# A change to a kernel

A Trainium2 kernel in raw Bass. Each change is traced through the code before it is run; then its result is given, and at the end why.

## The inputs

From the reference program:

~~~python
D_MODEL = 1024
BATCH = 1
SEQ = 512
DEPTH = 2
DEC_BATCH = 8
DEC_SEQ = 16
PAST_LEN = 256
CHUNK = 64
N_HEADS = 8
N_KV_HEADS = 2
HEAD_DIM = 64
GQA_GROUP = N_HEADS // N_KV_HEADS
ATT_WIDTH = N_HEADS * HEAD_DIM
KV_WIDTH = N_KV_HEADS * HEAD_DIM
IDX_HEADS = 8
IDX_DIM = 32
TOPK_MAX = 256
Q_BLOCK = 128
SGU_GROUPS = 4
SGU_CHUNK = 128
SGU_WIDTH = 512
SGU_GDIM = SGU_WIDTH // SGU_GROUPS
N_GROUPS = 4
EXP_PER_GROUP = 8
EXP_TOPK = 2
EXP_HIDDEN = 128
ROPE_THETA = 10000.0
EPS = 1e-6
IN_SPLITS = (ATT_WIDTH, KV_WIDTH, KV_WIDTH, IDX_HEADS * IDX_DIM, IDX_DIM, IDX_HEADS, SGU_WIDTH, SGU_WIDTH, D_MODEL, D_MODEL)
IN_OFFSETS = tuple(int(o) for o in np.cumsum(IN_SPLITS)[:-1])
IN_COLS = int(sum(IN_SPLITS))
kernel_name = 'hybrid_dsa_sgu_hmoe_stream_step'
_drawn_inputs = setup_inputs
def setup_inputs(seed: int = 0) -> dict:
    key = jax.random.key(seed)
    ks = jax.random.split(key, 23)
    def nrm(k, shape, scale):
        return scale * jax.random.normal(k, shape, jnp.float32)
    L, D = DEPTH, D_MODEL
    return {
        'x_prompt': nrm(ks[0], (BATCH, SEQ, D), 1.0),
        'x_sample': nrm(ks[1], (DEC_BATCH, DEC_SEQ, D), 1.0),
        'cache_k': nrm(ks[2], (L, DEC_BATCH, PAST_LEN, N_KV_HEADS, HEAD_DIM), 1.0),
        'cache_v': nrm(ks[3], (L, DEC_BATCH, PAST_LEN, N_KV_HEADS, HEAD_DIM), 1.0),
        'cache_kidx': nrm(ks[4], (L, DEC_BATCH, PAST_LEN, IDX_DIM), 1.0),
        'norm1': 1.0 + nrm(ks[5], (L, D), 0.02),
        'w_in': nrm(ks[6], (L, D, IN_COLS), D ** -0.5),
        'sgu_ln_g': 1.0 + nrm(ks[7], (L, SGU_WIDTH), 0.02),
        'sgu_ln_b': nrm(ks[8], (L, SGU_WIDTH), 0.02),
        'sgu_w': nrm(ks[9], (L, SGU_GROUPS, SGU_CHUNK, SGU_CHUNK), SGU_CHUNK ** -0.5),
        'sgu_b': 1.0 + nrm(ks[10], (L, SGU_GROUPS, SGU_CHUNK), 0.1),
        'w_pa': nrm(ks[11], (L, ATT_WIDTH, D), ATT_WIDTH ** -0.5),
        'w_pb': nrm(ks[12], (L, SGU_WIDTH, D), SGU_WIDTH ** -0.5),
        'w_out': nrm(ks[13], (L, D, D), D ** -0.5),
        'norm2': 1.0 + nrm(ks[14], (L, D), 0.02),
        'w_rg': nrm(ks[15], (L, D, N_GROUPS), D ** -0.5),
        'b_rg': nrm(ks[16], (L, N_GROUPS), 0.01),
        'w_re': nrm(ks[17], (L, D, N_GROUPS * EXP_PER_GROUP), D ** -0.5),
        'b_re': nrm(ks[18], (L, N_GROUPS * EXP_PER_GROUP), 0.01),
        'w_eg': nrm(ks[19], (L, N_GROUPS, EXP_PER_GROUP, D, EXP_HIDDEN), D ** -0.5),
        'w_eu': nrm(ks[20], (L, N_GROUPS, EXP_PER_GROUP, D, EXP_HIDDEN), D ** -0.5),
        'w_ed': nrm(ks[21], (L, N_GROUPS, EXP_PER_GROUP, EXP_HIDDEN, D), EXP_HIDDEN ** -0.5),
        'final_norm': 1.0 + nrm(ks[22], (D,), 0.02),
    }
def setup_inputs(seed=0):
    import zlib
    import numpy as np
    out = dict(_drawn_inputs(seed))
    spreads = {}
    factors = {'sgu_ln_b': 2.982, 'b_rg': 2.946, 'final_norm': 2.816}
    for name, (base, spread) in spreads.items():
        noise = np.random.default_rng([zlib.crc32(name.encode()), seed]).standard_normal(out[name].shape)
        drawn = base * np.exp(spread * noise) if base else spread * noise
        out[name] = jnp.asarray(drawn.astype(out[name].dtype))
    for name, factor in factors.items():
        out[name] = (out[name] * factor).astype(out[name].dtype)
    return out
~~~

## The kernel

This version passes the check below. Parts that the changes do not touch are left out, as marked.

~~~python
from contextlib import ExitStack
import numpy as np
import concourse.bass as bass
from concourse import mybir
F32, I32, U32 = mybir.dt.float32, mybir.dt.int32, mybir.dt.uint32
ALU = mybir.AluOpType
ACT = mybir.ActivationFunctionType
AX = mybir.AxisListType
P = 128
DEPTH, D = 2, 1024
SEQ, STREAMS, FRAMES, PAST = 512, 8, 16, 256
PT = SEQ // P
NT = PT + 1
ROWS = NT * P
KD = D // P
HEADS, KV, HD = 8, 2, 64
GQ = HEADS // KV
IH, ID = 8, 32
# ... lines 19 to 22 left out
ATT_SCALE = HD ** -0.5
COLS = 4136
K0, V0, QI0, KI0, WI0 = 512, 640, 768, 1024, 1056
QKV_W = 1064
KW = (QKV_W - K0) // 2
SK0 = (0, QI0)
Q_REP = 272
U0, VS0, GA0, GB0 = 1064, 1576, 2088, 3112
BLK = 512
TOPK_P, TOPK_S = 128, 68
KEYS = [P * (t + 1) for t in range(PT)] + [PAST + FRAMES]
MB_AT = [sum(KEYS[:t]) for t in range(NT)]
MB_W = sum(KEYS)
NEG = -3.3e38
SEL = -3.4e38
OFF = -1e30
SLOTS = 4
# ... lines 40 to 53 left out
YBUF = 2
AT_TABLE = 1220
AT_OVER = AT_TABLE + 2 * COLS_T
# ... lines 57 to 89 stand in the diff
    ctx = ExitStack()
    with ctx:
        def sb(name, shape):
# ... lines 93 to 98 left out
        qkv = sb("qkv", [P, NT, QKV_W])
        uv = sb("uv", [P, 2, NT, BLK])
        ring = sb("ring", [P, SLOTS, SLOT_W])
# ... lines 102 to 104 left out
        kt = sb("kt", [P, SEQ])
        scr = sb("scr", [P, 2048])
# ... lines 107 to 110 left out
        pair = sb("pair", [P, 4, P])
        own = sb("own", [P, STREAMS])
# ... lines 113 to 120 left out
        more = sb("more", [P, 4096])
        counted = sb("counted", [P, (ALWAYS + 2 * REST) * (EXPERTS + 1)])
        ss, rs = stat[:, 0:5], stat[:, 5:10]
        mx, nmx, den, rden = (stat[:, 60 + PBUF * i:60 + PBUF * (i + 1)] for i in range(4))
        moments = stat[:, 18:28].rearrange("p (t c) -> p t c", c=2)
        lrs = stat[:, 28:33]
# ... lines 127 to 131 left out
        kit = att[:, :, :].rearrange("p a b -> p (a b)")[:, 1024:1536]
        kis = att[:, :, :].rearrange("p a b -> p (a b)")[:, 1536:1536 + 2 * KEYS[PT]].rearrange(
            "p (s k) -> p s k", s=2)
# ... lines 135 to 147 stand in the diff
        relu_b = [scr[:, 512 * i:512 * i + 512] for i in range(4)]
        ln_g, ln_b = (ring[:, SU % SLOTS, 2048 + 512 * i:2560 + 512 * i] for i in range(2))
        xn = [scr[:, 0:1024], scr[:, 1024:2048]]
        sgw_t = [scr[:, 0:512].rearrange("p (g i) -> p g i", g=SG),
                 scr[:, 512:1024].rearrange("p (g i) -> p g i", g=SG)]
# ... lines 153 to 183 left out
        before = scr[:, 1728:1856]
# ... lines 185 to 210 left out
        banks = [ctx.enter_context(nc.psum_tensor(f"bank{i}", [P, BLK], F32)) for i in range(8)]
# ... lines 212 to 225 left out
        x_over, y_over = sem("x_over"), sem("y_over")
        params, ln_loaded, wr_loaded = sem("params"), sem("ln_loaded"), sem("wr_loaded")
        kv_out, sguv_out = sem("kv_out"), sem("sguv_out")
# ... lines 229 to 235 stand in the diff
                 "sw_psum sw_done sg_psum sg_used sgt_psum sgt_done mg_gate mg_proj mg_sig mg_done "
# ... lines 237 to 243 stand in the diff
         sw_psum, sw_done, sg_psum, sg_used, sgt_psum, sgt_done, mg_gate, mg_proj, mg_sig, mg_done,
         mt_psum, mt_done, xo_psum, xo_done, r_psum, r_exp, r_sub, gu_psum, silu_done, h_done,
         xd_out, chosen_ready, count_psum, experts_known, onehot_ready, table_psum, table_ready,
         xin_psum, xin_ready, ht_psum, ht_ready, turn, over_free, over_sent, over_w, y_ready, y_psum, dve_chain, act_chain) = made = [sem(n) for n in names]
# ... lines 248 to 251 left out
        assert [s.num - first.num for s in layer_sems] == list(range(len(layer_sems)))
# ... lines 253 to 263 left out
        def next_layer(eng, key):
            eng.drain().then_inc(arrived, 1)
# ... lines 266 to 282 left out
        def _(sp):
# ... lines 284 to 289 left out
            with sp.Fori(0, DEPTH) as L:
# ... lines 291 to 308 left out
                for u in range(16):
# ... lines 310 to 337 left out
                    elif u == VCU:
                        for hf in range(2):
                            load(u, at(u)[:, 1024 * hf:1024 * hf + 1024].rearrange("p (n c) -> p n c", n=8),
                                 a["cache_v"][L].rearrange("b (t p) g d -> p (b t) (g d)", p=P)[:, 8 * hf:8 * hf + 8, :])
                    elif u == SU:
                        load(u, at(u)[:, 0:512].rearrange("p (g j) -> p g j", g=SG),
                             a["sgu_w"][L].rearrange("g i j -> i g j"))
                    elif u in GAU:
                        cols(u, GA0 + BLK * GAU.index(u))
                    elif u in GBU:
                        cols(u, GB0 + BLK * GBU.index(u))
                    elif u in PABU:
                        c0 = BLK * PABU.index(u)
                        for g in range(KV):
                            load(u, at(u)[64 * g:64 * g + 64, 0:2048].rearrange("p (j c) -> p j c", j=GQ),
# ... lines 353 to 360 left out
                for e, done in ((3, 13), (4, 14), (5, 14), (6, 15), (7, 15), (8, 16)):
                    sp.wait_ge(unit_done, done)
                    expert(e, EXPERTS * L + e)
                for t in range(NT):
                    sp.wait_ge(xn_ready, NT + t + 1)
                    sp.dma_start(xd[t * P:(t + 1) * P, :], xn2[t]).then_inc(xd_out, 16)
                sp.wait_ge(r_psum, 1)
                expert(9, EXPERTS * L + 9)
                def two_experts(b, rows):
                    sp.wait_ge(gu_psum, b - PLACES // 2 + 1)
# ... lines 371 to 406 left out
        def _(pool):
            def power(dst, src, scale, ready, n, out_sem, w=NT):
                pool.wait_ge(ready, n)
                pool.tensor_scalar(dst, src, scale, EPS, ALU.mult, ALU.add).then_inc(s_pool, 1)
                pool.wait_ge(s_pool, 1)
                pool.sem_clear(s_pool)
                pool.tensor_tensor(dst, dst, half[:, 0:w], ALU.pow).then_inc(out_sem, 1)
# ... lines 414 to 445 left out
            with pool.Fori(0, DEPTH) as L:
# ... lines 447 to 449 left out
                for b in range(STREAMS):
                    q = slice(FRAMES * b, FRAMES * (b + 1))
                    pool.dma_start(sbias[q, 1, :], a["sgu_b"][L][:, 0:FRAMES].rearrange("g i -> i g")).then_inc(params, 16)
                    pool.dma_start(corner[q, :, :], a["sgu_w"][L][:, 0:FRAMES, 0:FRAMES].rearrange("g i j -> i g j")).then_inc(params, 16)
                for t in range(NT):
                    pool.wait_ge(turned_idx, t + 1)
# ... lines 456 to 459 left out
                    pool.tensor_copy(dst.rearrange("p (c d) -> p c d", c=4),
                                     over(qkv[:, t, KI0:KI0 + ID], 4, 1, [P, 4, ID])).then_inc(rep_done, 1)
                for t in range(NT):
                    pool.wait_ge(rope_done, t + 1)
                    for c0, w, n in ((K0, P, 0), (V0, P, 1), (KI0, ID, 2)):
# ... lines 465 to 469 left out
                            dst = dst.rearrange("b t d -> (b t) d") if n == 2 else dst.rearrange("b t g d -> (b t) (g d)")
                        pool.dma_start(dst, qkv[:, t, c0:c0 + w]).then_inc(kv_out, 16)
# ... lines 472 to 502 stand in the diff
                pool.wait_ge(s_psum, NAU)
                pool.dma_start(wr[:, :, 0:NG], a["w_rg"][L].rearrange("(p k) c -> p k c", k=KD)).then_inc(wr_loaded, 16)
                pool.dma_start(wr[:, :, NG:], a["w_re"][L].rearrange("(p k) c -> p k c", k=KD)).then_inc(wr_loaded, 16)
# ... lines 506 to 543 left out
        def _(pe):
            pe.wait_ge(s_ident, 1)
            idm = ident[:, :]
# ... lines 547 to 557 left out
            with pe.Fori(0, DEPTH) as L:
                def unit(u):
                    return ring[:, u % SLOTS, :]
                def wait_unit(u):
                    pe.wait_ge(slot[u % SLOTS], landed(u))
# ... lines 563 to 570 left out
                def proj_job(n):
                    u, t = PROJ_JOBS[n]
                    if t == 0:
                        wait_unit(u)
                    if u == KU:
                        pe.wait_ge(xt_done, 2 * t + 2)
                    if n >= 4:
                        pe.wait_ge(proj_free, n - 3)
                    mm = project(u, t, banks[4 + n % 4][:, 0:width(u)], width(u))
                    mm.then_inc(proj_psum, 1)
                    if t == NT - 1 and u != IU:
                        pe.drain().then_inc(unit_done, 1)
                def fill(n):
                    job, k0, k1 = FILL_AT[n]
                    u, t = PROJ_JOBS[job]
                    if k0 == 0:
                        if t == 0:
                            wait_unit(u)
                        pe.wait_ge(proj_free, job)
                    rhs = unit(u).rearrange("p (k c) -> p k c", k=KD)
                    for k in range(k0, k1):
                        mm = pe.matmul(banks[7][:, :], xt[:, k, t * P:(t + 1) * P], rhs[:, k, :],
                                       start=(k == 0), stop=(k == KD - 1))
                    if k1 == KD:
                        mm.then_inc(proj_psum, 1)
                        if t == NT - 1:
                            pe.drain().then_inc(unit_done, 1)
# ... lines 598 to 644 left out
                for j in range(2):
                    pe.wait_ge(idx_relu, 2 * IH - 3 + j)
# ... lines 647 to 655 left out
                pe.wait_ge(idx_relu, IH * len(IDX_TILES))
                pe.wait_ge(rope_done, PT)
                for t in range(PT):
                    mm = pe.transpose(banks[0][:, t * P:(t + 1) * P], qkv[:, t, K0:K0 + P], idm)
                mm.then_inc(qk_psum, 1)
                for j in range(GQ):
                    for t in range(PT):
# ... lines 663 to 679 stand in the diff
                                mm = pe.transpose(out[:, 256 * s + 128 * h:256 * s + 128 * h + 128],
# ... lines 681 to 748 stand in the diff
                                mm = pe.matmul(o4[:, :, q0:q0 + FRAMES], vc[:, b, h, r],
# ... lines 750 to 770 stand in the diff
                    if m == 0:
                        src = unit(SU)[:, 0:512]
                    else:
                        src = unit(SU)[:, 1024:1536]
# ... lines 775 to 777 left out
                pe.drain().then_inc(unit_done, 1)
                pe.wait_ge(sw_done, 2)
                for t in range(NT):
                    pe.wait_ge(ln_done, 2 * NT + t + 1)
# ... lines 782 to 787 left out
                pe.wait_ge(o_done, NT)
# ... lines 789 to 943 left out
        def _(act):
            def squares(t, junk, done):
                act.activation(junk, x[:, t, :], ACT.Square, accum_out=ss[:, t:t + 1]).then_inc(done, 1)
            def rows(phase, t):
                if phase == 0 and t >= 2:
                    act.wait_ge(xt_psum, 2 * (t - 1))
                act.activation(xn2[t] if phase else xn[t % 2], x[:, t, :], ACT.Copy,
                               scale=rs[:, t:t + 1]).then_inc(xn_ready, 1)
# ... lines 952 to 955 left out
            with act.Fori(0, DEPTH) as L:
                for t in range(NT):
                    rows(0, t)
                def proj_out(n):
                    u, t = PROJ_JOBS[n]
                    act.wait_ge(proj_psum, n + 1)
                    b = banks[4 + n % 4 if n < DENSE_JOBS else 7]
                    if u == QU:
                        ins = act.activation(qkv[:, t, 0:BLK].rearrange("p (j g d) -> p g j d", g=KV, j=GQ),
                                             b[:, :].rearrange("p (g j d) -> p g j d", g=KV, j=GQ), ACT.Copy)
                    elif u == KU:
# ... lines 967 to 974 stand in the diff
                act.wait_ge(kx_psum, 1)
                act.activation(kis[:, :, 0:PAST], banks[0][:, :].rearrange("p (s k) -> p s k", s=2), ACT.Copy).then_inc(kx_done, 1)
                proj_out(2 * NT)
                for i, dst in enumerate((kit, qit[:, 0, :], qit[:, 1, :])):
                    act.wait_ge(kx_psum, i + 2)
                    act.activation(dst, banks[1 + i][:, :], ACT.Copy).then_inc(kx_done, 1)
                act.wait_ge(kx_psum, 5)
                for c in range(4):
                    r = slice(ID * c, ID * c + ID)
                    src = banks[0][r, 0:P].rearrange("p (s q) -> p s q", s=2)[:, :, FRAMES * c:FRAMES * c + FRAMES]
# ... lines 985 to 987 left out
                for at, t in enumerate(IDX_TILES):
                    if at >= 2:
                        proj_out(2 * NT + at)
                    for h in range(IH):
                        m = IH * at + h
                        act.wait_ge(idx_psum, m + 1)
                        if m >= 4:
                            act.wait_ge(idx_used, m - 3)
                        act.activation(relu_b[m % 4][:, 0:KEYS[t]], banks[m % 4][:, 0:KEYS[t]], ACT.Relu).then_inc(idx_relu, 1)
                proj_out(2 * NT + 4)
                for i, dst in enumerate([kt[:, :]] + [qt[:, j, :] for j in range(GQ)]):
                    act.wait_ge(qk_psum, i + 1)
# ... lines 1000 to 1051 stand in the diff
                    act.activation(scr[:, 512 * m:512 * m + 512], banks[6 + m][:, :], ACT.Copy).then_inc(sw_done, 1)
                for t in range(NT):
                    act.wait_ge(sgt_psum, t + 1)
                    act.activation(sgt[:, :, t * P:(t + 1) * P],
                                   banks[4 + t % 4][:, :].rearrange("p (g q) -> p g q", g=SG), ACT.Copy).then_inc(sgt_done, 1)
# ... lines 1057 to 1064 left out
                for n in range(2 * NT):
                    t, hf = divmod(n, 2)
                    act.wait_ge(mt_psum, n + 1)
                    act.activation(xt[:, 4 * hf:4 * hf + 4, t * P:(t + 1) * P],
                                   banks[n % 4][:, :].rearrange("p (k q) -> p k q", k=4), ACT.Copy).then_inc(mt_done, 1)
                for t in range(NT):
                    act.wait_ge(xo_done, 2 * t + 2)
                    squares(t, xn2[t], sq_done)
                    act.wait_ge(rs_ready, t + 1)
# ... lines 1074 to 1113 left out
        def _(dve):
            V = nc.vector
            count, last = [0], {}
            def then(ins):
                count[0] += 1
                ins.then_inc(dve_chain, 1)
                dve.wait_ge(dve_chain, count[0])
# ... lines 1121 to 1128 left out
            def rotate(t, c0, heads, d, table):
                h2 = d // 2
                src = qkv[:, t, c0:c0 + heads * d].rearrange("p (h a i) -> p h a i", a=2, i=h2)
# ... lines 1132 to 1142 left out
            def select_round(t, r):
                s, best, k = score(t), bests[t - 1], TOPK_P if t < PT else TOPK_S
                step(t, V.max, best, s)
                if k - 8 * r < 8:
                    step(t, V.memset, best[:, k - 8 * r:8], SEL)
                step(t, V.match_replace, out=s, in_to_replace=best, in_values=s, imm_value=SEL)
                if k - 8 * r <= 8:
                    step(t, V.tensor_scalar, s, s, SEL, OFF, ALU.not_equal, ALU.mult)
            def step(t, make, *args, **kwargs):
# ... lines 1152 to 1168 left out
            def dispatch(L):
# ... lines 1170 to 1198 left out
                src, dst, step = need, scan_a, 1
                while step < EXPERTS:
                    V.tensor_copy(dst[:, 0:step], src[:, 0:step])
                    then(V.tensor_tensor(dst[:, step:], src[:, step:], src[:, :EXPERTS - step], ALU.add))
                    src, dst, step = dst, (scan_b if dst is scan_a else scan_a), 2 * step
# ... lines 1204 to 1238 left out
            with dve.Fori(0, DEPTH) as L:
# ... lines 1240 to 1253 left out
                dve.wait_ge(turned_idx, NT)
                def turn_rows(t):
                    dve.wait_ge(proj_free, 2 * NT + t + 1)
                    rotate(t, 0, HEADS + KV, HD, rope_t[:, t, 0:HD])
                    V.nop().then_inc(rope_done, 1)
# ... lines 1259 to 1272 left out
                turn_rows(3)
                for t in range(1, PT):
                    ins = V.memset(score(t)[0:64, KEYS[t] - 64:], NEG)
# ... lines 1276 to 1281 stand in the diff
                        dve.wait_ge(proj_free, 4 * NT)
                    if what == 0:
                        then(V.bn_stats(bns, uv[:, 1, t, :]))
                    else:
# ... lines 1286 to 1337 stand in the diff
                w4 = sw[:, 0:512].rearrange("p (g j) -> p g j", g=SG)
                low = over(tril[:, :], SG, 1, [P, SG, P])
                V.tensor_tensor(w4, w4, low, ALU.mult).then_inc(swm_ready, 1)
                ws = sw[:, 1024:1536].rearrange("p (g b j) -> p g b j", g=SG, b=STREAMS)
                for g in range(SG):
                    ins = V.tensor_tensor(ws[:, g, :, :], over(corner[:, g, :], STREAMS, 1, [P, STREAMS, FRAMES]),
                                          own[:, :].unsqueeze(2).broadcast_to([P, STREAMS, FRAMES]), ALU.mult)
                then(ins)
# ... lines 1346 to 1351 stand in the diff
                        ins = V.scalar_tensor_tensor(u, banks[t % 4][:, g * P:(g + 1) * P],
                                                     sbias[:, t // PT, g:g + 1], u, ALU.add, ALU.mult)
                    ins.then_inc(sg_used, 1)
                for n in range(2 * NT):
# ... lines 1356 to 1363 left out
                    if n == 2 * NT - 1:
                        dve.wait_ge(rows_sent, 1)
                    V.tensor_tensor(uv[:, c, t, :], t1, t2, ALU.add).then_inc(mg_done, 1)
                def residual(n):
# ... lines 1368 to 1370 left out
                    V.tensor_tensor(xs, xs, banks[5 + n % 3][:, :], ALU.add).then_inc(xo_done, 1)
# ... lines 1372 to 1477 left out
~~~

## The check

Each version is built for the chip and then run in the instruction-level simulator with its race detector on. The run must end, and the outputs must be finite and agree with the reference within bounds. A version can fail by a data race, a semaphore race, a deadlock, NaN or inf, wrong values, a read of memory that it has not written, or a refusal by the build. The simulator fills memory that was never written with NaN and refuses most reads of bytes that still belong to an earlier tile.

## Change 1, to the kernel above

~~~diff
--- before.py
+++ after.py
@@ -57,33 +57,28 @@
 AT_WIDE = AT_OVER + ALWAYS + 2 * REST + 1 + 2 * XBUF
 assert AT_WIDE + 3 * COLS_T <= sum(KEYS)
 NOWHERE = 1e6
-(KU, IU, QU, VU, UU, KCU, VCU, SU) = range(8)
+(KU, IU, QU, KCU, VU, UU, VCU, SU) = range(8)
 GAU, GBU, PABU = (8, 11), (9, 12), (10, 13)
 OUTU = (14, 15)
 IDX_TILES = (1, 2, 3, 4)
 PROJ_JOBS = [(u, t) for u in (KU, IU, QU, VU, UU) for t in range(NT)]
-DENSE_JOBS = 3 * NT + 1
+DENSE_JOBS = 4 * NT
 UNIT_DMAS = {u: 1 for u in range(16)} | {IU: 3, KCU: 4, VCU: 2, PABU[0]: 4, PABU[1]: 4}
 def landed(u):
     return 16 * sum(UNIT_DMAS[v] for v in range(u + 1) if v % SLOTS == u % SLOTS)
 PBUF = 4
-SBANK = (0, 1, 6)
+LBANK = (0, 1, 5, 6)
 PROMPT_UNITS = [(t, j, g) for t in range(PT) for j in range(GQ) for g in range(KV)]
 STREAM_UNITS = [(PT, j, g) for g in range(KV) for j in range(GQ)]
 ATT_UNITS = PROMPT_UNITS + STREAM_UNITS
 NPU, NAU = len(PROMPT_UNITS), len(ATT_UNITS)
-LOOK = 3
-QUERIES_AT = {NPU: 0, NPU + GQ: 1}
-FILL = ([(2 * i + h, DENSE_JOBS + i, 4 * h, 4 * h + 4) for i in range(4) for h in range(2)]
-        + [(8 + 3 * i + h, DENSE_JOBS + 4 + i, 3 * h, min(3 * h + 3, KD)) for i in range(5) for h in range(3)])
-FILL_AT = {n: (job, k0, k1) for n, job, k0, k1 in FILL}
-KEYS_AT = {10: (0, 0), 12: (0, 1), 14: (0, 2), 18: (1, 0), 20: (1, 1), 23: (1, 2)}
-assert FILL[-1][1:] == (5 * NT - 1, 6, KD) and FILL[-1][0] < 23 < NPU - LOOK
-ROUNDS = {1: [3, 3, 3, 3, 2, 2], 2: [2] * 8, 3: [2] * 8, PT: [2, 2, 1, 1, 1, 1, 1]}
-ROUNDS_FROM = {1: 0, 2: 6, 3: 14, PT: 22}
-LN_FROM = 9
-def with_values(n):
-    return n < NPU or (n - NPU) % GQ == GQ - 1
+NPP, NAP = NPU // 2, NAU // 2
+TILE_OF = [ATT_UNITS[2 * p][0] for p in range(NAP)]
+FILL_AT = {3 * i + h: (DENSE_JOBS + i, 3 * h, min(3 * h + 3, KD)) for i in range(NT) for h in range(3)}
+assert max(FILL_AT) < NPP
+ROUNDS = {1: (-2, [16]), 2: (-1, [12, 2, 2]), 3: (2, [2] * 8), PT: (10, [1, 2, 2, 2, 2])}
+def with_values(p):
+    return p < NPP or (p - NPP) % 2 == 1
 def over(ap, n, axis, shape):
     return ap.unsqueeze(axis).broadcast_to(shape)
 def build(nc, a, o):
@@ -135,13 +130,14 @@
         sgt_flat = sgt[:, :, :].rearrange("p a b -> p (a b)")
         qis = sgt_flat[:, 0:2048].rearrange("p (s h q) -> p s h q", s=2, h=IH)
         qt = sgt_flat[:, 0:2048].rearrange("p (j r) -> p j r", j=GQ)
-        qts = sgt_flat[:, 0:2048].rearrange("p (s j q) -> p s j q", s=4, j=GQ)
+        qts = [more[:, 2048 * g:2048 * g + 2048].rearrange("p (s j q) -> p s j q", s=4, j=GQ) for g in range(KV)]
         ki_rep = kt[:, :]
         qis_rep = more[:, 2048:3072].rearrange("p (h c d) -> p h c d", h=IH, c=4)
         kis_rep = more[:, 3072:3200]
         ks_rep = [sgt_flat[:, 2048:2176], sgt_flat[:, 2176:2304]]
         def score(t):
             return mb[:, MB_AT[t]:MB_AT[t] + KEYS[t]]
+        q_rep = [scr[:, 512 * g:512 * g + 512] for g in range(KV)]
         probs = [scr[:, 512 * i:512 * i + 512] for i in range(PBUF)]
         probs_t = [ring[:, VCU % SLOTS, 2048 + 512 * i:2560 + 512 * i] for i in range(PBUF)]
         probs_t4 = ring[:, VCU % SLOTS, 2048:2048 + 512 * PBUF].rearrange("p (j c) -> p j c", j=PBUF)
@@ -229,7 +225,7 @@
         first = sem("arrived")
         arrived = first
         slot = [sem(f"slot{i}") for i in range(SLOTS)]
-        names = ("rden_ready ks_rep_done turned_idx unit_done rows_sent sq_done x_new rs_ready xn_ready "
+        names = ("rden_ready u_ready ks_rep_done turned_idx unit_done rows_sent sq_done x_new rs_ready xn_ready "
                  "xt_psum xt_done proj_psum proj_free rope_done rep_done kx_psum kx_done qis_done idx_psum "
                  "idx_relu idx_used qk_psum qk_done s_psum p_raw p_exp p_ready pt_psum pt_done "
                  "pv_done o_psum o_done ks_psum ks_done qts_done ln_stat ln_rs ln_done swm_ready "
@@ -237,7 +233,7 @@
                  "mt_psum mt_done xo_psum xo_done r_psum r_exp r_sub gu_psum silu_done h_done "
                  "xd_out chosen_ready count_psum experts_known onehot_ready table_psum table_ready "
                  "xin_psum xin_ready ht_psum ht_ready turn over_free over_sent over_w y_ready y_psum dve_chain act_chain").split()
-        (rden_ready, ks_rep_done, turned_idx, unit_done, rows_sent, sq_done, x_new, rs_ready, xn_ready,
+        (rden_ready, u_ready, ks_rep_done, turned_idx, unit_done, rows_sent, sq_done, x_new, rs_ready, xn_ready,
          xt_psum, xt_done, proj_psum, proj_free, rope_done, rep_done, kx_psum, kx_done, qis_done, idx_psum,
          idx_relu, idx_used, qk_psum, qk_done, s_psum, p_raw, p_exp, p_ready, pt_psum, pt_done,
          pv_done, o_psum, o_done, ks_psum, ks_done, qts_done, ln_stat, ln_rs, ln_done, swm_ready,
@@ -472,31 +468,30 @@
                 pool.wait_ge(unit_done, SU - SLOTS + 1)
                 pool.dma_start(ln_g, a["sgu_ln_g"][L].partition_broadcast(P)).then_inc(ln_loaded, 16)
                 pool.dma_start(ln_b, a["sgu_ln_b"][L].partition_broadcast(P)).then_inc(ln_loaded, 16)
-                pool.wait_ge(qk_psum, 1 + GQ)
+                pool.wait_ge(rope_done, NT)
                 for g in range(KV):
                     c0 = K0 + HD * g
                     pool.tensor_copy(ks_rep[g].rearrange("p (c d) -> p c d", c=2),
                                      over(qkv[:, PT, c0:c0 + HD], 2, 1, [P, 2, HD])).then_inc(ks_rep_done, 1)
+                pool.wait_ge(idx_used, IH * len(IDX_TILES))
                 for g in range(KV):
-                    if g:
-                        power(lrs, moments[:, :, 1], 1.0, ln_stat, 1, ln_rs)
-                        pool.wait_ge(ln_rs, 1)
-                        for step in range(3):
-                            for t in range(NT):
-                                v = uv[:, 1, t, :]
-                                if step == 0:
-                                    ins = pool.tensor_scalar(v, v, moments[:, t, 0:1], lrs[:, t:t + 1], ALU.subtract, ALU.mult)
-                                else:
-                                    pool.wait_ge(ln_done, NT * (step - 1) + t + 1)
-                                    pool.wait_ge(ln_loaded, 32 * L + 32)
-                                    ins = pool.tensor_tensor(v, v, (ln_g, ln_b)[step - 1], (ALU.mult, ALU.add)[step - 1])
-                                ins.then_inc(ln_done, 1)
-                        pool.wait_ge(ln_done, 3 * NT)
-                        pool.dma_start(o[8][L].rearrange("b t c -> (b t) c"), uv[:, 1, PT, :]).then_inc(sguv_out, 16)
-                        pool.wait_ge(ks_psum, 7)
                     q = qkv[:, PT, 0:512].rearrange("p (j g d) -> p j g d", g=KV, j=GQ)[:, :, g, :]
-                    pool.tensor_copy(qkv[:, 0:GQ, Q_REP:Q_REP + P].rearrange("p j (c d) -> p j c d", c=2),
+                    pool.tensor_copy(q_rep[g].rearrange("p (j c d) -> p j c d", j=GQ, c=2),
                                      q.unsqueeze(2).broadcast_to([P, GQ, 2, HD])).then_inc(rep_done, 1)
+                power(lrs, moments[:, :, 1], 1.0, ln_stat, 1, ln_rs)
+                pool.wait_ge(ln_rs, 1)
+                for step in range(3):
+                    for t in range(NT):
+                        v = uv[:, 1, t, :]
+                        if step == 0:
+                            ins = pool.tensor_scalar(v, v, moments[:, t, 0:1], lrs[:, t:t + 1], ALU.subtract, ALU.mult)
+                        else:
+                            pool.wait_ge(ln_done, NT * (step - 1) + t + 1)
+                            pool.wait_ge(ln_loaded, 32 * L + 32)
+                            ins = pool.tensor_tensor(v, v, (ln_g, ln_b)[step - 1], (ALU.mult, ALU.add)[step - 1])
+                        ins.then_inc(ln_done, 1)
+                pool.wait_ge(ln_done, 3 * NT)
+                pool.dma_start(o[8][L].rearrange("b t c -> (b t) c"), uv[:, 1, PT, :]).then_inc(sguv_out, 16)
                 pool.wait_ge(kv_out, 48 * NT * L + 48 * NT)
                 pool.wait_ge(sguv_out, 16 * L + 16)
                 pool.sem_inc(rows_sent, 1)
@@ -663,17 +658,10 @@
                         mm = pe.transpose(banks[1 + j][:, t * P:(t + 1) * P], qkv[:, t, j * P:(j + 1) * P], idm)
                     mm.then_inc(qk_psum, 1)
                 proj_job(3 * NT)
-                pe.wait_ge(proj_free, 3 * NT)
                 pe.wait_ge(qk_done, 1 + GQ)
                 def stream_keys(g, step):
-                    out = banks[4 + g]
-                    if g == 0 and step == 0:
-                        wait_unit(KCU)
-                    if step == 0:
-                        pe.wait_ge(o_done, g + 1)
-                    if g or step:
-                        pe.wait_ge(ks_done, 3 * g + step)
                     if step < 2:
+                        out = banks[2 * g + step]
                         kc = unit(KCU)[:, 0:2048].rearrange("p (h g s c) -> p h g s c", h=2, g=KV, s=4)
                         for s in range(2):
                             for h in range(2):
@@ -681,68 +669,76 @@
                                                   kc[:, h, g, 2 * step + s, :], idm)
                     else:
                         pe.wait_ge(ks_rep_done, g + 1)
-                        mm = pe.transpose(out[:, 0:P], ks_rep[g], idm)
+                        pe.wait_ge(ks_done, g + 1)
+                        mm = pe.transpose(banks[g][:, 0:P], ks_rep[g], idm)
                     mm.then_inc(ks_psum, 1)
-                    if (g, step) == (1, 2):
-                        pe.drain().then_inc(unit_done, 1)
                 def stream_queries(g):
-                    pe.wait_ge(ks_done, 6)
                     pe.wait_ge(rep_done, NT + 1 + g)
-                    if g:
-                        pe.wait_ge(qts_done, 4 * g)
+                    pe.wait_ge(ks_done, 3 + g)
+                    for j in range(GQ):
+                        mm = pe.transpose(banks[2 + g][:, j * P:(j + 1) * P], q_rep[g][:, j * P:(j + 1) * P], idm)
+                    mm.then_inc(ks_psum, 1)
+                wait_unit(KCU)
+                for g in range(KV):
+                    for step in range(2):
+                        stream_keys(g, step)
+                pe.drain().then_inc(unit_done, 1)
+                proj_job(3 * NT + 1)
+                for g in range(KV):
+                    stream_keys(g, 2)
+                for g in range(KV):
+                    stream_queries(g)
+                for n in range(3 * NT + 2, DENSE_JOBS):
+                    proj_job(n)
+                pe.wait_ge(proj_free, DENSE_JOBS - 1)
+                pe.wait_ge(ks_done, 6)
+                def logits(p):
+                    t = TILE_OF[p]
+                    if p >= 2:
+                        pe.wait_ge(p_raw, p - 1)
+                    for n in (2 * p, 2 * p + 1):
+                        t, j, g = ATT_UNITS[n]
+                        out = banks[LBANK[n % 4]][:, 0:KEYS[t]]
+                        if t < PT:
+                            r = slice(HD * g, HD * g + HD)
+                            mm = pe.matmul(out, qt[r, j, t * P:(t + 1) * P], kt[r, 0:KEYS[t]], start=True, stop=True)
+                        else:
+                            for s in range(4):
+                                mm = pe.matmul(out, qts[g][:, s, j, :], qkv[:, s, SK0[g]:SK0[g] + KEYS[t]],
+                                               start=(s == 0), stop=(s == 3))
+                        mm.then_inc(s_psum, 1)
+                def probs_transposes(p):
+                    if p == 0:
+                        pe.wait_ge(qts_done, 2)
+                    for n in (2 * p, 2 * p + 1):
+                        t, j, g = ATT_UNITS[n]
+                        pe.wait_ge(p_ready, n + 1)
+                        if n >= 2:
+                            pe.wait_ge(pt_done, n - 1)
+                        blocks = range(t + 1) if t < PT else (0, 1, 3)
+                        for i, c in enumerate(blocks):
+                            mm = pe.transpose(banks[2 + n % 2][:, i * P:(i + 1) * P],
+                                              probs[n % PBUF][:, c * P:(c + 1) * P], idm)
+                        mm.then_inc(pt_psum, 1)
+                def values(p):
+                    t, j, g = ATT_UNITS[2 * p]
+                    pe.wait_ge(pt_done, 2 * p + 2)
+                    if p and TILE_OF[p - 1] != t or p == NPP + 1:
+                        pe.wait_ge(o_done, t)
+                    if t < PT:
+                        for c in range(t + 1):
+                            for h in range(KV):
+                                r = slice(HD * h, HD * h + HD)
+                                mm = pe.matmul(banks[4][r, j * P:(j + 1) * P], qkv[:, c, V0 + HD * h:V0 + HD * h + HD],
+                                               probs_t[(2 * p + h) % PBUF][:, c * P:(c + 1) * P],
+                                               start=(c == 0), stop=(c == t))
                     else:
-                        pe.wait_ge(proj_free, 5 * NT)
-                    for j in range(GQ):
-                        mm = pe.transpose(banks[7][:, j * P:(j + 1) * P], qkv[:, j, Q_REP:Q_REP + P], idm)
-                    mm.then_inc(ks_psum, 1)
-                def logits(n):
-                    t, j, g = ATT_UNITS[n]
-                    if n in QUERIES_AT:
-                        stream_queries(g)
-                    if n >= len(SBANK):
-                        pe.wait_ge(p_raw, n - len(SBANK) + 1)
-                    out = banks[SBANK[n % len(SBANK)]][:, 0:KEYS[t]]
-                    if t < PT:
                         r = slice(HD * g, HD * g + HD)
-                        mm = pe.matmul(out, qt[r, j, t * P:(t + 1) * P], kt[r, 0:KEYS[t]], start=True, stop=True)
-                    else:
-                        for s in range(4):
-                            if n in QUERIES_AT:
-                                pe.wait_ge(qts_done, 4 * g + s + 1)
-                            mm = pe.matmul(out, qts[:, s, j, :], qkv[:, s, SK0[g]:SK0[g] + KEYS[t]],
-                                           start=(s == 0), stop=(s == 3))
-                    mm.then_inc(s_psum, 1)
-                def probs_transposes(n):
-                    t, j, g = ATT_UNITS[n]
-                    pe.wait_ge(p_ready, n + 1)
-                    if n >= 2:
-                        pe.wait_ge(pt_done, n - 1)
-                    blocks = range(t + 1) if t < PT else (0, 1, 3)
-                    for i, c in enumerate(blocks):
-                        mm = pe.transpose(banks[2 + n % 2][:, i * P:(i + 1) * P],
-                                          probs[n % PBUF][:, c * P:(c + 1) * P], idm)
-                    mm.then_inc(pt_psum, 1)
-                def values(n):
-                    t, j, g = ATT_UNITS[n]
-                    pe.wait_ge(pt_done, n + 1)
-                    if t >= 2 and g == 0 and (t == PT or j == 0):
-                        pe.wait_ge(o_done, t - 1)
-                        if t < PT:
-                            pe.wait_ge(ks_done, 3 * (t - 1))
-                    o_b = banks[4 + t % 2]
-                    v = slice(V0 + HD * g, V0 + HD * g + HD)
-                    r = slice(HD * g, HD * g + HD)
-                    if t < PT:
-                        pt = probs_t[n % PBUF]
-                        for c in range(t + 1):
-                            mm = pe.matmul(o_b[r, j * P:(j + 1) * P], qkv[:, c, v], pt[:, c * P:(c + 1) * P],
-                                           start=(c == 0), stop=(c == t))
-                    else:
-                        if n == NPU + GQ - 1:
+                        if g == 0:
                             wait_unit(VCU)
                         vc = unit(VCU)[:, 0:2048].rearrange("p (b t c) -> p b t c", b=STREAMS, t=2)
-                        o4 = o_b[r, :].rearrange("p (j q) -> p j q", j=GQ)
-                        pe.matmul(o4, qkv[:, PT, v], probs_t4[:, :, 2 * P:3 * P], start=True, stop=False)
+                        o4 = banks[4][r, :].rearrange("p (j q) -> p j q", j=GQ)
+                        pe.matmul(o4, qkv[:, PT, V0 + HD * g:V0 + HD * g + HD], probs_t4[:, :, 2 * P:3 * P], start=True, stop=False)
                         for b in range(STREAMS):
                             for h in range(2):
                                 q0 = FRAMES * b
@@ -750,21 +746,19 @@
                                                probs_t4[:, :, h * P + q0:h * P + q0 + FRAMES], start=False,
                                                stop=(b == STREAMS - 1 and h == 1))
                     mm.then_inc(pv_done, 1)
-                    if n == NAU - 1 or ATT_UNITS[n + 1][0] != t:
+                    if p == NAP - 1 or TILE_OF[p + 1] != t:
                         pe.drain().then_inc(o_psum, 1)
-                for n in range(LOOK):
-                    logits(n)
-                for n in range(NAU):
-                    probs_transposes(n)
-                    if n + LOOK < NAU:
-                        logits(n + LOOK)
-                    if n in FILL_AT:
-                        fill(n)
-                    if n in KEYS_AT:
-                        stream_keys(*KEYS_AT[n])
-                    if n >= 1 and with_values(n - 1):
-                        values(n - 1)
-                values(NAU - 1)
+                logits(0)
+                logits(1)
+                for p in range(NAP):
+                    if p + 2 < NAP:
+                        logits(p + 2)
+                    if p in FILL_AT:
+                        fill(p)
+                    probs_transposes(p)
+                    if p >= 1 and with_values(p - 1):
+                        values(p - 1)
+                values(NAP - 1)
                 pe.drain().then_inc(unit_done, 1)
                 for m in range(2):
                     pe.wait_ge(swm_ready, m + 1)
@@ -967,8 +961,10 @@
                         ins = act.activation(qkv[:, t, K0:K0 + KW], b[:, 0:KW], ACT.Copy)
                     elif u == IU:
                         ins = act.activation(qkv[:, t, K0 + KW:QKV_W], b[:, 0:KW], ACT.Copy)
+                    elif u == VU:
+                        ins = act.activation(uv[:, 1, t, :], b[:, :], ACT.Gelu_apprx_tanh)
                     else:
-                        ins = act.activation(uv[:, (UU, VU).index(u), t, :], b[:, :], ACT.Gelu_apprx_tanh)
+                        ins = act.activation(uv[:, 0, t, :], b[:, :], ACT.Copy)
                     ins.then_inc(proj_free, 1)
                 for n in range(2 * NT):
                     proj_out(n)
@@ -1000,52 +996,68 @@
                     act.activation(dst, banks[i][:, :], ACT.Copy).then_inc(qk_done, 1)
                 proj_out(3 * NT)
                 def stream_keys(g, step):
-                    act.wait_ge(ks_psum, 3 * g + step + 1)
-                    act.wait_ge(kv_out, 48 * NT * L + 48 * NT)
+                    act.wait_ge(ks_psum, 2 * g + step + 1 if step < 2 else 5 + g)
+                    if g == 1 and step == 0:
+                        act.wait_ge(kv_out, 48 * NT * L + 48 * NT)
                     if step < 2:
                         ins = act.activation(qkv[:, 2 * step:2 * step + 2, SK0[g]:SK0[g] + PAST],
-                                             banks[4 + g][:, :].rearrange("p (s k) -> p s k", s=2), ACT.Copy)
+                                             banks[2 * g + step][:, :].rearrange("p (s k) -> p s k", s=2), ACT.Copy)
                     else:
                         for c in range(2):
                             r = slice(HD * c, HD * c + HD)
-                            src = banks[4 + g][r, 0:P].rearrange("p (s q) -> p s q", s=4)[:, :, FRAMES * c:FRAMES * c + FRAMES]
+                            src = banks[g][r, 0:P].rearrange("p (s q) -> p s q", s=4)[:, :, FRAMES * c:FRAMES * c + FRAMES]
                             ins = act.activation(qkv[r, 0:4, SK0[g] + PAST:SK0[g] + PAST + FRAMES], src, ACT.Copy)
                     ins.then_inc(ks_done, 1)
+                stream_keys(0, 0)
+                stream_keys(0, 1)
+                proj_out(3 * NT + 1)
+                stream_keys(1, 0)
+                stream_keys(1, 1)
+                stream_keys(0, 2)
+                stream_keys(1, 2)
+                for n in range(3 * NT + 2, DENSE_JOBS):
+                    proj_out(n)
                 def exps(n):
                     t, k = ATT_UNITS[n][0], n % PBUF
-                    act.wait_ge(p_raw, n + 1)
+                    act.wait_ge(p_raw, n // 2 + 1)
                     act.activation(probs[k][:, 0:KEYS[t]], probs[k][:, 0:KEYS[t]], ACT.Exp,
                                    bias=nmx[:, k:k + 1], scale=ATT_SCALE, accum_out=den[:, k:k + 1]).then_inc(p_exp, 1)
                 def normalise(n):
                     t, k = ATT_UNITS[n][0], n % PBUF
-                    act.wait_ge(rden_ready, n + 1)
+                    act.wait_ge(rden_ready, n // 2 + 1)
                     act.activation(probs[k][:, 0:KEYS[t]], probs[k][:, 0:KEYS[t]], ACT.Copy,
                                    scale=rden[:, k:k + 1]).then_inc(p_ready, 1)
                 def probs_out(n):
                     t = ATT_UNITS[n][0]
                     act.wait_ge(pt_psum, n + 1)
                     if n >= PBUF:
-                        act.wait_ge(pv_done, n - PBUF + 1 if n < NPU + GQ else NPU + 1)
+                        act.wait_ge(pv_done, n // 2 - 1 if n // 2 <= NPP + 1 else NPP + 1)
                     w = KEYS[t] if t < PT else 3 * P
                     act.activation(probs_t[n % PBUF][:, 0:w], banks[2 + n % 2][:, 0:w], ACT.Copy).then_inc(pt_done, 1)
                 def tile_out(t):
                     act.wait_ge(o_psum, t + 1)
                     act.activation(att[:, :, t * P:(t + 1) * P],
-                                   banks[4 + t % 2][:, :].rearrange("p (j q) -> p j q", j=GQ), ACT.Copy).then_inc(o_done, 1)
+                                   banks[4][:, :].rearrange("p (j q) -> p j q", j=GQ), ACT.Copy).then_inc(o_done, 1)
                 exps(0)
-                for n in range(NAU):
-                    if n + 1 < NAU:
-                        exps(n + 1)
-                    normalise(n)
-                    if n >= 1:
-                        probs_out(n - 1)
-                    if n in FILL_AT and FILL_AT[n][2] == KD:
-                        proj_out(FILL_AT[n][0])
-                    if n in KEYS_AT:
-                        stream_keys(*KEYS_AT[n])
-                    if n >= 2 and ATT_UNITS[n - 2][0] != ATT_UNITS[n - 1][0]:
-                        tile_out(ATT_UNITS[n - 2][0])
+                exps(1)
+                for p in range(NAP):
+                    if p - 1 in FILL_AT and FILL_AT[p - 1][2] == KD:
+                        proj_out(FILL_AT[p - 1][0])
+                    if p >= 2 and TILE_OF[p - 2] != TILE_OF[p - 1]:
+                        tile_out(TILE_OF[p - 2])
+                    if p >= 1:
+                        probs_out(2 * p - 2)
+                        probs_out(2 * p - 1)
+                    normalise(2 * p)
+                    normalise(2 * p + 1)
+                    if p + 1 < NAP:
+                        exps(2 * p + 2)
+                        exps(2 * p + 3)
+                probs_out(NAU - 2)
                 probs_out(NAU - 1)
+                act.wait_ge(proj_free, 5 * NT)
+                for t in range(NT):
+                    act.activation(uv[:, 0, t, :], uv[:, 0, t, :], ACT.Gelu_apprx_tanh).then_inc(u_ready, 1)
                 tile_out(PT)
                 for m in range(2):
                     act.wait_ge(sw_psum, m + 1)
@@ -1276,6 +1288,11 @@
                 then(ins)
                 for t in IDX_TILES:
                     last[t] = count[0]
+                def select(t, p):
+                    begin, rounds = ROUNDS[t]
+                    if begin <= p < begin + len(rounds):
+                        for r in range(sum(rounds[:p - begin]), sum(rounds[:p - begin + 1])):
+                            select_round(t, r)
                 def ln_step(i):
                     t, what = divmod(i, 2)
                     if i == 0:
@@ -1286,52 +1303,54 @@
                         then(V.bn_aggr(moments[:, t, :], bns))
                     if i == 2 * NT - 1:
                         V.nop().then_inc(ln_stat, 1)
-                def masked_logits(n):
-                    t = ATT_UNITS[n][0]
-                    if n in QUERIES_AT:
-                        g = QUERIES_AT[n]
-                        dve.wait_ge(ks_psum, 7 + g)
-                        for s in range(4):
-                            V.tensor_tensor(qts[:, s, :, :], banks[7][:, :].rearrange("p (j q) -> p j q", j=GQ),
-                                            over(pair[:, s, :], GQ, 1, [P, GQ, P]), ALU.mult).then_inc(qts_done, 1)
-                    k = n % PBUF
-                    dve.wait_ge(s_psum, n + 1)
-                    if n and ATT_UNITS[n - 1][0] != t:
+                def masked_logits(p):
+                    t, k = TILE_OF[p], 2 * p % PBUF
+                    if p and TILE_OF[p - 1] != t:
                         dve.wait_ge(dve_chain, last[t])
-                    if n >= PBUF:
-                        dve.wait_ge(pt_psum, n - PBUF + 1)
-                    then(V.tensor_tensor_reduce(out=probs[k][:, 0:KEYS[t]], in0=banks[SBANK[n % len(SBANK)]][:, 0:KEYS[t]], in1=score(t),
-                                                scale=1.0, scalar=NEG, op0=ALU.add, op1=ALU.max,
-                                                accum_out=mx[:, k:k + 1]))
-                    V.tensor_scalar(nmx[:, k:k + 1], mx[:, k:k + 1], -ATT_SCALE, None, ALU.mult).then_inc(p_raw, 1)
-                def roots(n):
-                    t = ATT_UNITS[n][0]
-                    k = n % PBUF
-                    dve.wait_ge(p_exp, n + 1)
-                    ins = V.reciprocal(rden[:, k:k + 1], den[:, k:k + 1])
+                    for h in range(2):
+                        n = 2 * p + h
+                        dve.wait_ge(s_psum, n + 1)
+                        if n >= PBUF:
+                            dve.wait_ge(pt_psum, n - PBUF + 1)
+                        ins = V.tensor_tensor_reduce(out=probs[k + h][:, 0:KEYS[t]], in0=banks[LBANK[n % 4]][:, 0:KEYS[t]],
+                                                     in1=score(t), scale=1.0, scalar=NEG, op0=ALU.add, op1=ALU.max,
+                                                     accum_out=mx[:, k + h:k + h + 1])
+                        if h == 0:
+                            ins.then_inc(dve_chain, 1)
+                            count[0] += 1
+                    then(ins)
+                    V.tensor_scalar(nmx[:, k:k + 2], mx[:, k:k + 2], -ATT_SCALE, None, ALU.mult).then_inc(p_raw, 1)
+                def roots(p):
+                    t, k = TILE_OF[p], 2 * p % PBUF
+                    dve.wait_ge(p_exp, 2 * p + 2)
+                    ins = V.reciprocal(rden[:, k:k + 2], den[:, k:k + 2])
                     if t == PT:
                         then(ins)
-                        ins = V.scalar_tensor_tensor(probs[k][:, 3 * P:4 * P].rearrange("p (b i) -> p b i", b=STREAMS),
-                                                     over(probs[k][:, PAST:PAST + FRAMES], STREAMS, 1, [P, STREAMS, FRAMES]),
-                                                     rden[:, k:k + 1],
-                                                     own[:, :].unsqueeze(2).broadcast_to([P, STREAMS, FRAMES]),
-                                                     ALU.mult, ALU.mult)
+                        for h in range(2):
+                            ins = V.scalar_tensor_tensor(probs[k + h][:, 3 * P:4 * P].rearrange("p (b i) -> p b i", b=STREAMS),
+                                                         over(probs[k + h][:, PAST:PAST + FRAMES], STREAMS, 1, [P, STREAMS, FRAMES]),
+                                                         rden[:, k + h:k + h + 1],
+                                                         own[:, :].unsqueeze(2).broadcast_to([P, STREAMS, FRAMES]),
+                                                         ALU.mult, ALU.mult)
                     ins.then_inc(rden_ready, 1)
+                turn_rows(PT)
+                select(1, -2)
+                for g in range(KV):
+                    dve.wait_ge(ks_psum, 7 + g)
+                    for s in range(4):
+                        ins = V.tensor_tensor(qts[g][:, s, :, :], banks[2 + g][:, :].rearrange("p (j q) -> p j q", j=GQ),
+                                              over(pair[:, s, :], GQ, 1, [P, GQ, P]), ALU.mult)
+                    ins.then_inc(qts_done, 1)
+                select(2, -1)
                 masked_logits(0)
-                masked_logits(1)
-                for n in range(NAU):
-                    roots(n)
-                    if n + 2 < NAU:
-                        masked_logits(n + 2)
-                    if n == 0:
-                        turn_rows(PT)
-                    for t in IDX_TILES:
-                        i = n - ROUNDS_FROM[t]
-                        if 0 <= i < len(ROUNDS[t]):
-                            for r in range(sum(ROUNDS[t][:i]), sum(ROUNDS[t][:i + 1])):
-                                select_round(t, r)
-                    if LN_FROM <= n < LN_FROM + 2 * NT:
-                        ln_step(n - LN_FROM)
+                for p in range(NAP):
+                    roots(p)
+                    if p + 1 < NAP:
+                        masked_logits(p + 1)
+                    for t in (2, 3, PT):
+                        select(t, p)
+                    if p < 2 * NT:
+                        ln_step(p)
                 dve.wait_ge(params, 16 * 19 * L + 16 * 19)
                 dve.wait_ge(slot[SU % SLOTS], landed(SU))
                 sw = ring[:, SU % SLOTS, :]
@@ -1346,6 +1365,7 @@
                 ws4 = sw[:, 1024:1536].rearrange("p (g j) -> p g j", g=SG)
                 V.tensor_tensor(ws4, ws4, low, ALU.mult).then_inc(swm_ready, 1)
                 for t in range(NT):
+                    dve.wait_ge(u_ready, t + 1)
                     dve.wait_ge(sg_psum, t + 1)
                     for g in range(SG):
                         u = uv[:, 0, t, g * P:(g + 1) * P]
~~~

### Trace

**1. The hunks in order.**
- Constants: units renumbered KCU 3, VU 4, UU 5. DENSE_JOBS is 20. LBANK is (0,1,5,6). NPP=16, NAP=20, with new FILL_AT and ROUNDS.
- Aliases: `qts[g]` moves to `more`, and `q_rep[g]` is placed in `scr[0:1024]`.
- Semaphore `u_ready` is added to both lists at the same position.
- Pool: new waits for `ks_rep` and `q_rep`, with layer norm after both copies.
- PE: stream keys and queries come before attention, and logits, transposes and values go by pairs. Outputs use bank 4 alone.
- ACT: UU is copied first and Gelu is applied later. Keys come early, exps and normalise go by pairs.
- DVE: selection is moved, `masked_logits` and `roots` go by pairs, and `u_ready` is awaited.

**2. Ring order.** Slots by u%4 are KCU 3, VU 0, UU 1, VCU 2, SU 3. The retiring order is KU, IU, QU, then KCU by the drain after four key steps. VU (job 19), UU (job 24) and VCU follow. KCU's `unit_done` is 4 if the left-out lines give IU and QU theirs before it. SU and `ln_g`/`ln_b` enter slot 3 at `unit_done` 4, when KCU has been read. `landed(SU)` is 16*(4+1)=80 through the formula, so it follows the new order. Layer norm parameters occupy columns 2048:3072, clear of SU.

**3. Does Pool's early wait on `unit_done` 4 close a cycle?** Before that drain PE needs only `qk_done` 5, the KCU data and job 15. `ks_rep` is first awaited in `stream_keys(g, 2)`, after the drain. ACT's (1,0) waits for `kv_out`, whose tile PT copy needs `rope_done` 5. That comes from `turn_rows(PT)`, now before DVE's `ks_psum` wait and needing only `proj_free` 15 from job 14. No cycle forms. The removed `qk_psum` wait is implied too, since the drain follows those transposes.

**4. Counts of the key phase.** PE raises `ks_psum` to 4, then 5 and 6, then 7 and 8 for queries. ACT awaits 1, 2, 3, 4, 5, 6 in the same order, and DVE 7 and 8. Banks are 0,1,2,3, then 0 and 1 after `ks_done` 1 and 2, then 2 and 3 after `ks_done` 3 and 4. Every reuse names the reader it needs.

**5. ACT overwrites `qkv` earlier: is a row still wanted?** Group 0 writes columns 0:272 of tiles 0..3. PE's q transposes have completed before `ks_psum` 1, and the row copies to DRAM take K0, V0 and KI0 only. Group 1 writes 768:1040, overlapping KI0, and `act.wait_ge(kv_out, ...)` stands before its first write. The q of tile PT is in index 4, outside 0:4, so Pool can still read it.

**6. `q_rep` in `scr`.** It overlays relu buffers 0 and 1. Pool waits for `idx_used` 32, which covers all relu reads provided that the left-out index lines raise it once per head, as `m - 3` suggests. PE waits for `rep_done` 6 and 7. `masked_logits(0)` overwrites the area only after DVE has seen `ks_psum` 8, raised after the second transposes. The overlap is ordered.

**7. `qts` in `more`.** Group 1 covers `qis_rep` and `kis_rep`, which PE consumed before the key phase. DVE writes after `ks_psum` 7 or 8 and raises `qts_done` once per group on the last of four in-order writes. PE awaits 2 before the first probability transposes, long before logits(16), which is issued in trip 14. Other residents of `more[0:2048]` are in left-out lines, so none can be asserted.

**8. Projection banks.** Jobs 15..19 use banks 7,4,5,6,7. Bank 4 was also a q transpose target, closed by `qk_done` 5. Job 19 waits for `proj_free` 16, freeing bank 7. Before logits PE waits for `proj_free` 19 and `ks_done` 6, so 0, 1, 5, 6 and 4 are free. Fill job 20 waits for `proj_free` 20 before bank 7. Fills end at trips 2,5,8,11,14, and ACT empties them at 3,6,9,12,15. The fill of trip 3 waits for 21, which ACT raises at the start of its p=3, needing only trip 2's PE work.

**9. Pair logits.** Logits(2) waits for `p_raw` 1, and its banks 0,1 held pair 0. Logits(19), in trip 17, waits for 18, raised by pair 17. On DVE the h=0 increment and `then(ins)` add two to both count and semaphore, so `tensor_scalar` follows both maxima. `p_raw` therefore means both PSUM reads ended. The two row halves of a prompt pair target different banks. As the Trainium skill's PSUM page states, different row tiles may not share a bank at once, and these do not.

**10. Probability slots.** `masked_logits(2)` waits for `pt_psum` 1 and 2. It also follows `roots(1)`, which saw `p_exp` 4, so nmx and mx of pair 0 are dead. Exps await `p_raw` n//2+1, and normalise awaits `rden_ready` n//2+1. For PT the reciprocal is waited on by `then(ins)`, then two own-key products precede `rden_ready`. Normalise cannot rewrite columns 256:272 before those reads.

**11. `probs_out` and values.** n=4 waits for `pv_done` 1, n=34 for 16, n=36 and 39 for 17. Values increments total 16 after prompts, 17 at p=17 and 18 at p=19. At p=19 ACT needs values(17), in PE trip 18. That needs `p_ready` 37, 38 and `pt_done` 36 from ACT's p=18. The chain advances.

**12. Single output bank.** Values at p=4, 8, 12, 17 wait for `o_done` 1, 2, 3, 4. ACT's `tile_out` at p=5, 9, 13, 17 precedes its `probs_out`, and `o_psum` comes from PE trips 4, 8, 12, 16. For p=17, values runs in trip 18. Would the interleaved h groups clear each other's bits? The PSUM page confines a start to the bank times the written quadrants. h=0 takes partitions 0:64 and h=1 takes 64:128, so the partial sums stay separate. Later sg work follows `sw_done` 2, issued by ACT after `tile_out(PT)`.

**13. Selection.** Tile 1 runs 16 rounds at -2. Tile 2 runs 12+2+2 by p=1, tile 3 16 by p=9, and PT 1+8=9 by p=14. First uses are issued at p=3, 7, 11, 15, each after `dve_chain, last[t]`. 68 keys need nine rounds with the last trimmed to 4, so the count fits.

**14. Layer norm and late Gelu.** Steps 0..9 run at p 0..9 after `proj_free` 20, when VU is in place. Pool then gets `ln_stat`, with both q copies already issued. UU is copied raw. ACT waits for its own `proj_free` 25, applies Gelu in place and raises `u_ready`, and DVE waits for t+1 before multiplying. Values are unchanged by the delay.

**15. Weighing.** No printed place yields a fault. The riskiest access is `masked_logits(0)` writing over `q_rep`, closed by `dve.wait_ge(ks_psum, 7 + g)` at g=1. The remaining doubt is the left-out users of `more` and of the ring counts. The forecast is a pass.

Verdict before the run: it passes the check (chance of passing: 80 in 100).

### Result

The version failed with a data race.

~~~text
RaceCondition: Single-core race (core 0)
WRITE(ring) without proper synchronization with prior op READ(ring) which is Pool instruction #95, but this WRITE is only synchronized with Pool instructions through #83. The current op is SDMA packets on HWDGE queue of SP (qSPDynamicHW) engines 0,1,2,3,4,5,6,7,8,9,10,11,12,13,14,15 (#32 on engine 0).
Prior Instruction I-883 :  PL TensorTensor wait:S[ln_loaded]>=R[Pool_tmp_868] out=[dt.float32@uv_set+4608:[[5120, 128], [1, 512]]] in=[dt.float32@uv_set+4608:[[5120, 128], [1, 512]], dt.float32@ring_set+14336:[[16384, 128], [1, 512]]] op=AluOpType.mult  update:S[ln_done]++1
Current Instruction I-171 :  SP DMACopy out=[dt.float32@ring_set+12288:[[16384, 128], [512, 8], [1, 512]], R64[SP_bcreg0_lo:SP_bcreg0_hi]] in=[dt.float32@in_w_in_set:R[SP_tmp_169][[4136, 1024], [1, 1], [1, 512]], R64[SP_bcreg0_lo:SP_bcreg0_hi]] queue=qSPDynamicHW mode=Copy oob_is_err=True cce_op=AluOpType.bypass single_packet=False ant_dge_precooked=False  update:S[slot3]+=16
~~~

## Trying a fix

The message sets an SP load of all 4096 columns of ring slot 3 (12288 = 3*4096) against Pool #95, the multiply of `uv[:, 1, 4, :]` (2560 + 2048 = 4608) by `ln_g` at 14336 = 12288 + 2048; the load knows Pool only through #83. In that slot, GAU's unit 11 follows SU, so it likely waits for `unit_done` 8. PE's drain for SU raises that, knowing SU's readers but not layer norm. Before the change, Pool made its second query copy after layer norm, and PE's wait for `rep_done` NT + 2 carried the order. Now both copies precede `power(lrs, ...)`. The drain must follow all `ln_g` and `ln_b` reads: `ln_done` 3 * NT. Waiting there keeps the early copies; the existing `ln_done` waits come after it.

~~~diff
--- before.py
+++ after.py
@@ -770,4 +770,5 @@
                         mm = pe.transpose(banks[6 + m][:, g * P:(g + 1) * P], src[:, g * P:(g + 1) * P], idm)
                     mm.then_inc(sw_psum, 1)
+                pe.wait_ge(ln_done, 3 * NT)
                 pe.drain().then_inc(unit_done, 1)
                 pe.wait_ge(sw_done, 2)
~~~

Count 15 is reached only after the last `ln_b` addition, so the SU drain and the load behind it follow every parameter read. Pool's layer norm needs `ln_stat`, raised by DVE in trip 9, and the loaded parameters; neither needs this drain, so no cycle forms. PE's later waits for 11 to 15 become already met. The remaining risk is another race that this first report hid, perhaps in the left-out users of `more`. Chance of passing: 82 in 100.

The patched version passed the check.

The pass confirms that holding SU's drain until `ln_done` 15 removes the reported race, and the check reported no other fault; the patched version was not run on a chip. The patch cures the fault and keeps the early copies. It also holds PE's work for t=0 behind Pool's last addition, where PE previously needed only `ln_done` 11. A wait in SP's `GAU` branch before unit 11's load could order the refill without holding PE. The "likely" release count rests on left-out lines; the pass shows only that the load is released by PE work behind the added wait.

## Why change 1 failed

The deciding rule comes from the code and the message: a slot of `ring` may be refilled only after every reader of it has been awaited, directly or through a chain of waits, not only the main one.

The Trainium skill's overview states that engines synchronize only through semaphores, so on a chip Pool could multiply by columns of `w_in` in place of `ln_g`. Whether Pool would be late enough there was not tested.

The trace in hindsight. Step 14 stopped short: "Pool then gets `ln_stat`, with both q copies already issued." The sentence is true, but the step did not ask what the old order had guaranteed. The false statement is step 15's "No printed place yields a fault", and the forecast of a pass rests on it. Step 2 checked how the layer norm parameters enter slot 3 ("clear of SU") but not who overwrites them. Step 3 examined a removed wait without noting that the g=1 `rep_done` no longer followed `pool.wait_ge(ln_done, 3 * NT)`.

The printed code pointed to it. `ln_g` lies in `ring[:, SU % SLOTS, ...]`, unit 11 of `GAU = (8, 11)` has the same slot, and PE's `pe.drain().then_inc(unit_done, 1)` for SU stands before `pe.wait_ge(ln_done, 2 * NT + t + 1)`. The SP wait ahead of the load is left out, but Pool's `SU - SLOTS + 1` suggests the release rule. Step 15's remaining doubt named ring counts, not this second reader.

To carry over. When work is moved past a semaphore increment, list what that increment used to promise to others. For every ring slot or other reused buffer that the moved work reads, find the next refill and the wait that covers this reader as well as the main one.
